# A change to a kernel

A Trainium2 kernel in raw Bass. Each change is traced through the code before it is run; then its result is given, and at the end why.

## The inputs

From the reference program:

~~~python
D_MODEL = 1024
BATCH = 1
SEQ = 256
DEPTH = 2
D_CONV = D_MODEL // 2
D_POOL = D_MODEL // 2
CONV_K = 31
POOL_WINDOWS = (2, 4, 8, 16)
N_POOL_GROUPS = len(POOL_WINDOWS)
POOL_GROUP = D_POOL // N_POOL_GROUPS
POOL_OUT_GROUP = D_MODEL // N_POOL_GROUPS
N_BRANCHES = 2
D_IN = 2 * D_CONV + D_POOL + N_BRANCHES * D_MODEL
N_EXPERT_GROUPS = 4
EXPERTS_PER_GROUP = 8
N_EXPERTS = N_EXPERT_GROUPS * EXPERTS_PER_GROUP
TOP_K = 2
D_EXPERT = D_MODEL // 4
N_MOD = 6
EPS = 1e-6
HEAD_DIM = 64
N_HEADS = D_MODEL // HEAD_DIM
SWA_Q_HEADS = N_HEADS // 2
SWA_KV_HEADS = max(1, SWA_Q_HEADS // 4)
MOBA_HEADS = N_HEADS - SWA_Q_HEADS
SWA_WIDTH = SWA_Q_HEADS * HEAD_DIM
SWA_KV_WIDTH = SWA_KV_HEADS * HEAD_DIM
MOBA_WIDTH = MOBA_HEADS * HEAD_DIM
MIX_WIDTH = SWA_WIDTH + MOBA_WIDTH
IN_COLS = SWA_WIDTH + 2 * SWA_KV_WIDTH + 3 * MOBA_WIDTH
SWA_WINDOW = 128
SWA_BLOCK = 128
MOBA_BLOCK = 256
MOBA_TOPK = 3
MOBA_Q_CHUNK = 128
T5_BUCKETS = 32
T5_MAX_DIST = 128
N_MOD_2 = 9
def setup_inputs(seed=0):
    out = dict(first_inputs(seed))
    for name, value in second_inputs(seed + 1).items():
        if name != "x":
            out[name + "_2"] = value
    return out
def setup_inputs(seed=0):
    import zlib
    import numpy as np
    out = dict(_drawn_inputs(seed))
    spreads = {}
    factors = {'conv_b': 4.547,
     'conv_ln_g': 3.743,
     'conv_ln_b': 7.085,
     'b_conv_out': 5.677,
     'b_router_group': 27.118,
     'b_router_expert': 6.597,
     'mix_b_in_2': 5.396,
     'attn_sinks_2': 4.4,
     'group_gain_2': 7.184,
     'ada_b_2': 2.836}
    for name, (base, spread) in spreads.items():
        noise = np.random.default_rng([zlib.crc32(name.encode()), seed]).standard_normal(out[name].shape)
        drawn = base * np.exp(spread * noise) if base else spread * noise
        out[name] = __import__('jax').numpy.asarray(drawn.astype(out[name].dtype))
    for name, factor in factors.items():
        out[name] = (out[name] * factor).astype(out[name].dtype)
    return out
~~~

## The kernel

This version passes the check below. Parts that the changes do not touch are left out, as marked.

~~~python
import math
from contextlib import ExitStack
import numpy as np
import concourse.bass as bass
from concourse import mybir
F32 = mybir.dt.float32
ALU = mybir.AluOpType
ACT = mybir.ActivationFunctionType
X = mybir.AxisListType.X
P = 128
T = 256
D = 1024
KD = D // P
TH = T // P
# ... lines 15 to 22 left out
GRP = 4
EPG = 8
NE = GRP * EPG
# ... lines 26 to 31 left out
MAX_DIST = 128
NEG = -1e30
UNITS_FF = 2816 // 256
RING = 4
BUF = 3 * KD * 256
# ... lines 37 to 45 stand in the diff
UNITS_1 = 48
ADA_2 = [0, 1, 2, 3] + [6 + 2 * i for i in range(8)]
FFN_2A = [4, 5] + [7 + 2 * i for i in range(8)] + [22]
MIX_2, OUT_2, FFN_2B = [23, 24, 25], [26, 27, 28], 29
UNITS_2 = 40
# ... lines 51 to 54 left out
NR_1 = 92
ROWS_2 = dict(ada=(0, 72), pre=(72, 24), post=(96, 24))
NR_2 = 120
ROWS_3 = dict(q=(0, 4), k=(4, 1), qb=(5, 4), kb=(9, 4), gain=(13, 8))
NR_3 = 21
# ... lines 60 to 66 stand in the diff
def build(nc, a, out, scratch):
    with ExitStack() as ctx:
        def sb(name, shape):
            return ctx.enter_context(nc.sbuf_tensor(name, shape, F32))
        def sem(name):
            return ctx.enter_context(nc.semaphore(name))
# ... lines 73 to 77 left out
        silu = sb("silu", [P, 2, 2, T])
# ... lines 79 to 83 left out
        ident = sb("ident", [P, P])
        ones = sb("ones", [P, P])
# ... lines 86 to 89 left out
        mod = sb("mod", [P, 72])
        gs = sb("gs", [P, KD])
        cvec = sb("cvec", [P, 2 * KD])
        fvec = sb("fvec", [P, KD])
        wr = sb("wr", [P, KD, NL])
        rb = sb("rb", [P, NL])
        vbias = sb("vbias", [P, 640])
        sinks = sb("sinks", [P, SWA])
# ... lines 98 to 104 stand in the diff
            n = int(np.prod(shape))
            v = arena[:, at:at + n]
            if len(shape) == 2:
                v = v.rearrange("p (a b) -> p a b", a=shape[0])
            return v, at + n
        ga, at = carve(0, KD, T)
        gb, at = carve(at, KD, T)
        vpad, at = carve(at, KC, PAD + T)
        cv, at = carve(at, KC, T)
        sg, at = carve(at, KC, T)
        upad, at = carve(at, KC, UPAD + T)
# ... lines 116 to 129 stand in the diff
        va, at = carve(at, TH, P)
        qb, at = carve(at, 4, T)
        kb, at = carve(at, 4, T)
        vb, at = carve(at, TH, 2 * T)
        yT, at = carve(at, KD, T)
        sc, at = carve(at, 4, 384)
        pr, at = carve(at, 4, 384)
        pt, at = carve(at, 2, 384)
# ... lines 138 to 141 left out
        first_in, consts, init_t, init_v, bias_w, bias_r, bias_m, out_s, out_e, fin = (
            sem(n) for n in "first_in consts init_t init_v bias_w bias_r bias_m out_s out_e fin".split())
        arrived, all_in, layer_go = sem("arrived"), sem("all_in"), sem("layer_go")
        cleared = [sem(n) for n in NAMES] + [sem(n) for n in ("act_own", "dve_own", "pool_own", "pe_own")]
        S = Named(**{n: s for n, s in zip(NAMES, cleared)})
        act_own, dve_own, pool_own, pe_own = cleared[-4:]
        block = ctx.enter_context(nc.Block())
        class Own:
# ... lines 150 to 154 left out
            def wait(self):
                self.eng.wait_ge(self.s, self.n)
            def link(self, ins):
                self(ins)
                self.wait()
        def turn(blk, l, unit):
            return l * ((UNITS_1, UNITS_2)[blk] // RING) + (0, L * UNITS_1 // RING)[blk] + unit // RING
        def wait_landed(eng, blk, l, unit, extra=0):
            eng.wait_ge(landed[unit % RING], (turn(blk, l, unit) + extra + 1) * 48)
        def boundary(eng, own, n, clears=False):
            eng.drain().then_inc(arrived, 1)
            if clears:
                eng.wait_ge(arrived, (n + 1) * 4)
                eng.sem_inc(all_in, 1)
# ... lines 169 to 174 left out
        def w3(unit):
            return ring[:, unit % RING, :].rearrange("p (g k n) -> p g k n", g=3, k=KD)
        def wada(unit):
            return ring[:, unit % RING, :].rearrange("p (k n) -> p k n", k=KD)
        def wdown(unit):
            return ring[:, unit % RING, 2 * KD * 256:].rearrange("p (c n) -> p c n", c=2)
# ... lines 181 to 185 left out
        def _(sp):
            def acquire(blk, l, unit, extra=0):
                sp.wait_ge(free[unit % RING], turn(blk, l, unit) + extra + 1)
            def send(unit, dst, src):
                sp.dma_start(dst, src).then_inc(landed[unit % RING], 16)
# ... lines 191 to 318 left out
        def _(pe):
            own = Own(pe, pe_own)
            mm = nc.tensor.matmul
# ... lines 322 to 341 left out
            def vectors(n_a, n_b):
                pe.transpose(ps[:, 4, 0:n_a], stg[0:n_a, 0, :], ident[0:n_a, 0:n_a])
                pe.transpose(ps[:, 4, 128:128 + n_b], stg[0:n_b, 1, :], ident[0:n_b, 0:n_b]).then_inc(S.vec_t, 1)
            def gate_up(unit, banks, n, rhs):
                w = w3(unit)
                for k in range(KD):
                    r = rhs(k)
                    for c in range(2):
                        for g in range(2):
                            last = mm(ps[:, banks + c, g * n:(g + 1) * n], w[:, g, k, c * P:(c + 1) * P], r,
                                      start=(k == 0 and g == 0), stop=(k == KD - 1), skip_group_check=True)
                last.then_inc(S.gu, 1)
            def down(unit, slot, n, out_at, first, final):
                w = wdown(unit)
                for d in range(KD):
                    bank, col, opens = out_at(d)
                    for c in range(2):
                        last = mm(ps[:, bank, col:col + n], w[:, c, d * P:(d + 1) * P],
                                  act[:, slot, c, 0:n], start=(first and c == 0 and opens),
                                  stop=(final and c == 1), skip_group_check=True)
                last.then_inc(S.down, 1)
            def free_after(s, count, unit):
                pe.wait_ge(s, count)
# ... lines 365 to 400 stand in the diff
            pe.wait_ge(consts, 4)
            pe.transpose(ps[:, 4, 0:24], stg[0:24, 0, :], ident[0:24, 0:24]).then_inc(init_t, 1)
            for k in range(KD):
                for hf in range(TH):
                    at = k * T + hf * P
# ... lines 406 to 419 left out
            pe.sem_inc(free[3], 1)
            boundary(pe, own, 0)
            with pe.Fori(0, L) as l:
# ... lines 423 to 425 left out
                for u in range(3):
                    if u:
                        pe.wait_ge(S.ada_mod, u)
                    ada_sum(u, u % 2, 5)
                def ada_later(u):
                    pe.wait_ge(S.ada_mod, u)
                    ada_sum(u, u % 2, 5)
                for i in range(14):
# ... lines 434 to 456 left out
                    if g == 2 or i == 13:
                        pe.wait_ge(S.proj, i + 1)
                        pe.sem_inc(free[unit % RING], 1)
# ... lines 460 to 489 left out
                pe.sem_inc(free[BRANCH_1 % RING], 1)
                pe.wait_ge(S.mix, 4)
                for j in range(4):
# ... lines 493 to 498 left out
                    last.then_inc(S.o_t, 1)
                    if j % 2:
                        pe.wait_ge(S.o_t, j + 1)
                        pe.sem_inc(free[unit % RING], 1)
# ... lines 503 to 511 left out
                for hf in range(TH):
                    for k in range(KD):
                        at = hf * D + k * P
                        last = pe.transpose(ps[:, at // 512, at % 512:at % 512 + P], h[:, k, hf * P:(hf + 1) * P],
                                            ident[:])
# ... lines 517 to 568 stand in the diff
            with pe.Fori(0, L) as l:
                sum_squares(0)
                pe.wait_ge(small[1], (l + 1) * (16 * SMALL_2))
                vectors(NR_2, NR_3)
                for u in range(4):
                    if u:
                        pe.wait_ge(S.ada_mod, u)
                    ada_sum(u, u % 2, 3)
                for f in range(2):
# ... lines 578 to 584 left out
                    def up(unit, extra=0):
                        wait_landed(pe, 1, l, unit, extra)
                        gate_up(unit, 0, T, hk)
                    def dn(unit, slot, count, first=False, final=False):
                        pe.wait_ge(S.act, count)
                        down(unit, slot, T, by_pairs, first, final)
                        free_after(S.down, count, unit)
# ... lines 592 to 595 left out
                    with pe.Fori(0, 2) as i:
                        for j in range(4):
# ... lines 598 to 600 left out
                            if f == 0:
                                pe.wait_ge(S.ada_mod, i * 4 + j + 4)
# ... lines 603 to 613 left out
                    pe.wait_ge(S.ada_mod, 12)
                    def evicted(s, n):
                        pe.wait_ge(s, n)
                    def pair(bank, unit, g, c0):
# ... lines 618 to 620 left out
                        last.then_inc(S.mm, 1)
                    m0, m1, m2 = MIX_2
                    wait_landed(pe, 1, l, m0)
                    for b in range(2):
# ... lines 625 to 629 left out
                        last.then_inc(S.mm, 1)
# ... lines 631 to 634 left out
                    last.then_inc(S.mm, 1)
                    pe.wait_ge(S.mm, 3)
                    pe.sem_inc(free[m0 % RING], 1)
# ... lines 638 to 663 left out
                    for i in range(NH + 3):
                        if i < NH:
                            q, k, _ = head(i)
                            if i >= 2:
                                pe.wait_ge(S.sc, i - 1)
                            mm(ps[:, 4 + i % 2, 0:T], q[:, P:T], k, start=True, stop=True)
                            mm(ps[:, 4 + i % 2, T:384], q[:, 0:P], k[:, 0:P], start=True, stop=True).then_inc(S.S, 1)
                        t = i - 2
                        if 0 <= t < NH:
                            pe.wait_ge(S.p, t + 1)
                            if t >= 2:
                                pe.wait_ge(S.pt, t - 1)
# ... lines 676 to 680 left out
                        if t >= 0:
                            _, _, v = head(t)
                            pe.wait_ge(S.pt, t + 1)
# ... lines 684 to 686 left out
                            bank = t // 2 % 2
                            mm(ps[r:r + HD, bank, 0:T], v(0), pt[:, t % 2, 0:T], start=True, stop=False)
                            mm(ps[r:r + HD, bank, P:T], v(1), pt[:, t % 2, T:384], start=False, stop=True
                               ).then_inc(S.pv, 1)
                    sum_squares(3, 2)
                    for k in range(KD):
                        pe.wait_ge(S.yn, k + 1)
                    for c in range(KD):
# ... lines 695 to 697 left out
                        project(ps[:, 4 + c // 2, c % 2 * T:c % 2 * T + T],
                                lambda k: w3(unit)[:, g, k, c % 2 * P:c % 2 * P + P], lambda k: yT[:, k, :]
                                ).then_inc(S.mm, 1)
                        if c in (3, 5, 7):
                            pe.wait_ge(S.mm, 9 + c + 1)
                            pe.sem_inc(free[unit % RING], 1)
# ... lines 704 to 712 left out
        def _(eng):
            own = Own(eng, act_own)
            act_ = nc.scalar.activation
            def squares(n, src, ready, first, each=1):
                for k in range(KD):
                    if ready is not None:
                        eng.wait_ge(ready, first + k * each)
                    act_(tA[:, k, :], src(k), ACT.Square).then_inc(S.sq, 1)
# ... lines 721 to 724 left out
            def shift(p, at, mods):
                eng.wait_ge(S.ada_mod, mods)
                for k in range(KD):
                    eng.wait_ge(S.hn, KD * p + k + 1)
                    act_(h[:, k, :], h[:, k, :], ACT.Identity, bias=mod[:, at + k:at + k + 1]).then_inc(S.h, 1)
            def xk(k):
                return x[:, k, :]
# ... lines 732 to 760 stand in the diff
            act_(fvec[:], ps[:, 4, 16:24], ACT.Identity).then_inc(init_v, 1)
            eng.wait_ge(bias_w, 1)
            eng.dma_start(scratch, ga.rearrange("p k t -> p (k t)")[0:NH, 0:384]).then_inc(bias_r, 16)
            eng.wait_ge(bias_r, 16)
            toeplitz = bass.AP(scratch.tensor, 0, [[1, P], [384, NH], [1, T]])
            eng.dma_start(ring[:, 3, 0:NH * T].rearrange("p (h t) -> p h t", h=NH), toeplitz).then_inc(bias_r, 16)
            boundary(eng, own, 0)
            with eng.Fori(0, L) as l:
# ... lines 769 to 776 left out
                for pair in range(2):
                    eng.wait_ge(S.proj, 5 + pair)
                    eng.wait_ge(S.upad, 1)
                    act_(upad[:, 2 * pair:2 * pair + 2, UPAD:], ps[:, pair, :].rearrange("p (c t) -> p c t", c=2),
                         ACT.Identity).then_inc(S.ev, 1)
# ... lines 782 to 786 left out
                for c in range(KC):
                    eng.wait_ge(S.lnc, c + 1)
                    act_(sg[:, c, :], cv[:, c, :], ACT.Square).then_inc(S.lnq, 1)
                eng.wait_ge(S.ln2, 1)
                act_(std[:, 0:T], ps[:, 7, 0:T], ACT.Sqrt, bias=eps[:, 0:1], scale=1.0 / DC).then_inc(S.lnd, 1)
# ... lines 792 to 798 left out
                for j in range(4):
                    eng.wait_ge(S.ht_t, j + 1)
                    act_(tA.rearrange("p k t -> p (k t)")[:, j * 512:(j + 1) * 512], ps[:, j, :], ACT.Identity
                         ).then_inc(S.ht, 1)
                eng.wait_ge(S.log, 1)
# ... lines 804 to 826 stand in the diff
            boundary(eng, own, L + 1)
            with eng.Fori(0, L) as l:
                squares(0, xk, None, 0)
                root(0)
                shift(0, 0, 3)
                for f in range(2):
# ... lines 833 to 841 left out
                    eng.wait_ge(S.down, UNITS_FF * (f + 1))
# ... lines 843 to 852 left out
                    for n, (dst, c0, bank, name) in enumerate(tiles):
                        eng.wait_ge(S.mm, n + 1)
                        cs = range(1 if name == "k" else 2)
# ... lines 856 to 858 left out
                        last.then_inc(S.qk, 1)
                    for i in range(NH + 3):
                        if i < NH:
                            st = stat[:, i % 4, :]
                            eng.wait_ge(S.nm, i + 1)
# ... lines 864 to 871 left out
                        if 0 <= t < NH:
                            eng.wait_ge(S.T, t + 1)
                            if t >= 2:
                                eng.wait_ge(S.pv, t - 1)
                            act_(pt[:, t % 2, :], ps[:, 6 + t % 2, 0:384], ACT.Identity).then_inc(S.pt, 1)
                        t = i - 3
                        if t >= 0 and t % 2:
                            eng.wait_ge(S.pv, t + 1)
                            act_(yT[:, t // 2, :], ps[:, t // 2 % 2, 0:T], ACT.Identity).then_inc(S.y, 1)
# ... lines 881 to 890 left out
        def _(eng):
            v_ = nc.vector
            own = Own(eng, dve_own)
            def ada_unit(blk, l, unit, n, slot, cond, extra=0):
                wait_landed(eng, blk, l, unit, extra)
# ... lines 896 to 907 left out
            def ada_mod(n, bias_at, bank):
# ... lines 909 to 920 left out
            def product(slot, banks, n, count):
                eng.wait_ge(S.sil, count)
                if not isinstance(count, int) or count >= 3:
                    eng.wait_ge(S.down, count - 2)
                v_.tensor_tensor(act[:, slot, :, 0:n], silu[:, slot, :, 0:n], ps[:, banks:banks + 2, n:2 * n],
                                 ALU.mult).then_inc(S.act, 1)
# ... lines 927 to 949 left out
            with eng.Fori(0, L) as l:
# ... lines 951 to 971 left out
                def conv(c):
                    own(v_.tensor_scalar(cv[:, c, :], vpad[:, c, 0:T], vB[:, c:c + 1],
                                         row(vA, ROWS_1, "conv_b", c), ALU.mult, ALU.add))
                    for j in range(1, TAPS):
                        own.wait()
# ... lines 977 to 1006 left out
                for c in range(KC):
                    v_.tensor_tensor(cv[:, c, :], cv[:, c, :], rstd[:, 0:T], ALU.mult).then_inc(S.lnz, 1)
# ... lines 1009 to 1013 left out
                eng.wait_ge(S.ada_mod, 6)
                for j in range(KD):
                    eng.wait_ge(S.o_t, j // 2 + 1)
# ... lines 1017 to 1021 left out
                eng.wait_ge(S.ada_mod, 7)
# ... lines 1023 to 1028 left out
                gmax, gsum, gmin = rt[:, 92:94], rt[:, 94:96], rt[:, 96:98]
                m1, c1, m2, c2 = (rt[:, 98 + 2 * i:100 + 2 * i] for i in range(4))
                wa, wb = rt[:, 106:108], rt[:, 108:110]
                og = rt[:, 112:120].rearrange("p (h n) -> p h n", h=TH)
                o1, o2, tin, cand = (rt[:, 120 + 16 * i:136 + 16 * i].rearrange("p (h n) -> p h n", h=TH)
                                     for i in range(4))
# ... lines 1035 to 1045 stand in the diff
                    own.link(v_.tensor_tensor(tmp, values, wide(top, n), ALU.is_equal))
                    for hf in range(TH):
                        own(v_.scalar_tensor_tensor(tmp[:, hf, :], tmp[:, hf, :], -64.0, iota[:, 0:n],
                                                    ALU.mult, ALU.add))
                    own.wait()
# ... lines 1051 to 1053 left out
                    own.wait()
                    own.link(v_.tensor_copy(dst, tmp))
                eng.wait_ge(S.log_t, 1)
                for hf in range(TH):
                    own(v_.tensor_tensor(lg[:, hf, :], ps[:, 4, hf * NL:(hf + 1) * NL], rb[:], ALU.add))
                own.wait()
                own.link(v_.tensor_reduce(gmax, lg[:, :, 0:GRP], X, ALU.max))
# ... lines 1061 to 1071 stand in the diff
                own.link(v_.scalar_tensor_tensor(tin, o1, -3e38, tin, ALU.mult, ALU.add))
# ... lines 1073 to 1141 stand in the diff
            for k in range(KD):
                v_.scalar_tensor_tensor(x[:, k, :], x[:, k, :], fvec[:, k:k + 1], rstd[:, 0:T], ALU.mult, ALU.mult)
            boundary(eng, own, L + 1, clears=True)
            with eng.Fori(0, L) as l:
                def mod2(n):
                    ada_mod(n, 0, 3)
                def post(n, j, factor, gate_at, ready=None):
# ... lines 1149 to 1152 left out
                    for k in range(KD):
                        v_.scalar_tensor_tensor(h[:, k, :], ps[:, 4 + k // 2, k % 2 * T:k % 2 * T + T],
                                                gs[:, k:k + 1], rstd[:, 0:T], ALU.mult, ALU.mult
                                                ).then_inc(S.post, 1)
# ... lines 1157 to 1163 left out
                eng.wait_ge(S.ada_mod, 3)
                normalize(0, 0, 8, vA[:, 72:80])
                for f in range(2):
# ... lines 1167 to 1184 left out
                    eng.wait_ge(S.qk, 3)
# ... lines 1186 to 1188 left out
                    last.then_inc(S.vv, 1)
                    for hf in range(TH):
                        eng.wait_ge(S.mm, 8 + hf)
                        v_.tensor_tensor(vb[:, hf, :], ps[:, 3 * (1 - hf), :], vbias[:, P:], ALU.add
                                         ).then_inc(S.vv, 1)
                    for i in range(NH + 1):
                        if i < NH:
                            st = stat[:, i % 4, :]
                            bank = ps[:, 4 + i % 2, :]
# ... lines 1198 to 1200 left out
                            v_.scalar_tensor_tensor(sc[:, i % 4, T:384], bank[:, T:384], HD ** -0.5,
                                                    bias[:, i, P:T], ALU.mult, ALU.add).then_inc(S.sc, 1)
                            eng.wait_ge(S.sc, i + 1)
# ... lines 1204 to 1210 left out
                            last.then_inc(S.nm, 1)
# ... lines 1212 to 1223 left out
                    for k in range(KD):
                        v_.scalar_tensor_tensor(yT[:, k, :], yT[:, k, :], row(vB, ROWS_3, "gain", k),
                                                rstd[:, k // 4 * T:k // 4 * T + T], ALU.mult, ALU.mult
                                                ).then_inc(S.yn, 1)
# ... lines 1228 to 1230 left out
        def _(eng):
            g_ = nc.gpsimd
# ... lines 1233 to 1236 left out
            own.wait()
# ... lines 1238 to 1250 left out
            with eng.Fori(0, L) as l:
                g_.memset(upad[:, :, 0:UPAD], 0.0).then_inc(S.upad, 1)
# ... lines 1253 to 1256 left out
                src = upad
                for s in range(KC):
                    dst = (w1, w2)[s % 2]
                    own.wait()
                    own(g_.tensor_tensor(dst[:, s:, 1 << s:], src[:, s:, 1 << s:], src[:, s:, 0:UPAD + T - (1 << s)],
                                         ALU.add))
                    src = dst
                own.wait()
                for g, w in enumerate(WINDOWS):
                    s = (w1, w2)[g % 2]
                    own(g_.tensor_tensor(w1[:, g, UPAD:2 * UPAD], s[:, g, UPAD:2 * UPAD], invc[:, g, :], ALU.mult))
                    own(g_.tensor_scalar(w1[:, g, 2 * UPAD:], s[:, g, 2 * UPAD:], 1.0 / w, 1.0, ALU.mult, ALU.mult))
                own.wait()
                g_.tensor_tensor(w1[:, :, UPAD:], w1[:, :, UPAD:], upad[:, :, UPAD:], ALU.subtract
                                 ).then_inc(S.pooled, 1)
                for j in range(4):
# ... lines 1273 to 1280 stand in the diff
                for n in range(3):
                    for k in range(KD):
                        eng.wait_ge(S.post, KD * n + k + 1)
                        g_.tensor_tensor(x[:, k, :], x[:, k, :], h[:, k, :], ALU.add).then_inc(S.xp, 1)
                boundary(eng, own, l + L + 2)
# ... lines 1286 to 1317 left out
~~~

## The check

Each version is built for the chip and then run in the instruction-level simulator with its race detector on. The run must end, and the outputs must be finite and agree with the reference within bounds. A version can fail by a data race, a semaphore race, a deadlock, NaN or inf, wrong values, a read of memory that it has not written, or a refusal by the build. The simulator fills memory that was never written with NaN and refuses most reads of bytes that still belong to an earlier tile.

## Change 1, to the kernel above

~~~diff
--- before.py
+++ after.py
@@ -37,9 +37,8 @@
 COLS = 768
 AC = COLS // P
 ARENA = 10560
-SLOTS = 2 * T
-NARROW = 64
-HGW = SLOTS + T
+WINDOWS_MAX = T // P
+SLOTS = GRP * P
 ADA_1 = [0, 1, 2, 4, 6, 8, 10, 12]
 WIN_1 = [3, 5, 7, 9, 11]
 BRANCH_1, OUT_1, EXPERT_1 = 13, [14, 15], 16
@@ -60,7 +59,7 @@
 SMALL_1, SMALL_2 = 13, 14
 NAMES = ("vec_t vec ada_acc ada_sum ada_mod sq sum std rstd hn h proj ev v conv ln1 lnc lnq ln2 lnd lnr lnz lns "
          "upad pooled yb_t yb ya_t ya mix o_t xm log_t log ada_part lexp pad ht_t ht sel rank route gath_t gath "
-         "wt_t wt yt_t yt gu sil act down yev scat xe mm qk vv S sc nm e p T pt pv y yn post xp end").split()
+         "gt_t gt cs_t cs gu sil act at_t at down yg sc_t xs xe mm qk vv S sc nm e p T pt pv y yn post xp end").split()
 class Named(dict):
     def __getattr__(self, name):
         return self[name]
@@ -98,7 +97,8 @@
         rt = sb("rt", [P, 664])
         iota = sb("iota", [P, SLOTS])
         before = sb("before", [P, P])
-        starts = ctx.enter_context(nc.sbuf_tensor("starts", [1, NE + 1], mybir.dt.int32))
+        most = ctx.enter_context(nc.sbuf_tensor("most", [1, 1], mybir.dt.int32))
+        cslot = sb("cslot", [P, WINDOWS_MAX, NE])
         stat = sb("stat", [P, 4, 8])
         ps = ctx.enter_context(nc.psum_tensor("ps", [P, 8, 512], F32))
         def carve(at, *shape):
@@ -116,14 +116,16 @@
         w1, at = carve(at, KC, UPAD + T)
         w2, at = carve(at, KC, UPAD + T)
         assert at <= ARENA
-        hg, at = carve(0, KD, HGW)
-        gsel, w_at = carve(at, TH, SLOTS)
-        wsel, _ = carve(w_at, TH, SLOTS)
-        yg, at = carve(at, KD, HGW)
-        wselT, at = carve(at, SLOTS // P, T)
+        hg, at = carve(0, WINDOWS_MAX, KD * SLOTS)
+        hg = hg.rearrange("p w (k s) -> p w k s", k=KD)
+        gsel, _ = carve(at, WINDOWS_MAX, TH * SLOTS)
+        gsel = gsel.rearrange("p w (h s) -> p w h s", h=TH)
+        yg, at = carve(at, WINDOWS_MAX, D)
+        gselT, at = carve(at, WINDOWS_MAX, GRP * T)
+        gselT = gselT.rearrange("p w (g t) -> p w g t", g=GRP)
+        actT, at = carve(at, 2, WINDOWS_MAX * 2 * P)
+        actT = actT.rearrange("p s (w c n) -> p s w c n", w=WINDOWS_MAX, c=2)
         assert at <= ARENA + 2 * KD * T
-        gsel2, _ = carve(w_at + TH * SLOTS, TH, SLOTS)
-        ytok, _ = carve(0, SLOTS // P, D)
         htok = tA.rearrange("p k t -> p (k t)").rearrange("p (h d) -> p h d", h=TH)
         qa, at = carve(0, 4, T)
         ka, at = carve(at, 1, T)
@@ -365,36 +367,66 @@
                 pe.sem_inc(free[unit % RING], 1)
             def by_pairs(d):
                 return 4 + d // 2, d % 2 * T, d % 2 == 0
-            def experts(l, n):
-                narrow = n == NARROW
-                def up(unit, extra, slot, e, acted=None):
-                    at = pe.value_load(starts[0:1, bass.ds(e, 1)], min_val=0, max_val=SLOTS)
-                    if acted is not None:
-                        pe.wait_ge(S.act, acted)
-                    wait_landed(pe, 0, l, unit, extra)
-                    gate_up(unit, 2 * slot, n, lambda k: hg[:, k, bass.ds(at, n)])
-                def dn(unit, slot, e):
+            def experts(l, nw):
+                def up(e, k0, k1):
+                    unit = EXPERT_1 + e
+                    if k0 == 0:
+                        wait_landed(pe, 0, l, unit)
+                        need = e - 1 if nw == 1 else e
+                        if need > 0:
+                            pe.wait_ge(S.act, need)
+                    g = e // EPG
+                    for k in range(k0, k1):
+                        for w in range(nw):
+                            last = mm(ps[:, e % 2 if nw == 1 else w, :], hg[:, w, k, g * P:(g + 1) * P],
+                                      w3(unit)[:, 0:2, k, :], start=(k == 0), stop=(k == KD - 1))
+                    if k1 == KD:
+                        last.then_inc(S.gu, 1)
+                def turn_act(e):
                     pe.wait_ge(S.act, e + 1)
-                    place = (lambda d: (4 + slot, d * n, d == 0)) if narrow else by_pairs
-                    down(unit, slot, n, place, True, True)
+                    if e:
+                        pe.wait_ge(S.at, e)
+                    if e % EPG == 0 and e:
+                        pe.wait_ge(S.xs, 4 * (e // EPG))
+                    for w in range(nw):
+                        for c in range(2):
+                            last = pe.transpose(ps[:, 2, (2 * w + c) * P:(2 * w + c + 1) * P],
+                                                act[:, e % 2, w, c * P:(c + 1) * P], ident[:])
+                    last.then_inc(S.at_t, 1)
+                def down_slots(e):
+                    unit = EXPERT_1 + e
+                    pe.wait_ge(S.at, e + 1)
+                    if e % EPG == 0 and e:
+                        pe.wait_ge(S.yg, e // EPG)
+                    for w in range(nw):
+                        for c in range(2):
+                            for n in range(2):
+                                last = mm(ps[:, 4 + 2 * w + n, :], actT[:, e % 2, w, c, :],
+                                          wdown(unit)[:, c, n * 512:(n + 1) * 512],
+                                          start=(e % EPG == 0 and c == 0), stop=(e % EPG == EPG - 1 and c == 1))
+                    last.then_inc(S.down, 1)
                     free_after(S.down, e + 1, unit)
-                up(EXPERT_1, 0, 0, 0)
-                up(EXPERT_1 + 1, 0, 1, 1)
-                dn(EXPERT_1, 0, 0)
-                for e in range(1, 3):
-                    up(EXPERT_1 + e + 1, 0, (e + 1) % 2, e + 1, e)
-                    if not narrow:
-                        pe.wait_ge(S.yev, e)
-                    elif e >= 2:
-                        pe.wait_ge(S.yev, e - 1)
-                    dn(EXPERT_1 + e, e % 2, e)
-                with pe.Fori(0, (NE - 4) // 4) as i:
-                    for j in range(4):
-                        up(EXPERT_1 + 4 + j, i, j % 2, i * 4 + 4 + j, i * 4 + 3 + j)
-                        pe.wait_ge(S.yev, i * 4 + (2 if narrow else 3) + j)
-                        dn(EXPERT_1 + 3 + j, (3 + j) % 2, i * 4 + 3 + j)
-                pe.wait_ge(S.yev, NE - 2 if narrow else NE - 1)
-                dn(EXPERT_1 + NE - 1, (NE - 1) % 2, NE - 1)
+                def scatter(g):
+                    pe.wait_ge(S.yg, g + 1)
+                    for p in range(4):
+                        if 4 * g + p >= 2:
+                            pe.wait_ge(S.xs, 4 * g + p - 1)
+                        for c in range(2):
+                            for w in range(nw):
+                                at = (2 * p + c) * P
+                                last = mm(ps[:, 3 - p % 2, c * T:(c + 1) * T], yg[:, w, at:at + P],
+                                          gselT[:, w, g, :], start=(w == 0), stop=(w == nw - 1))
+                        last.then_inc(S.sc_t, 1)
+                up(0, 0, KD)
+                for e in range(NE):
+                    if e + 1 < NE:
+                        up(e + 1, 0, KD // 2)
+                    turn_act(e)
+                    if e + 1 < NE:
+                        up(e + 1, KD // 2, KD)
+                    down_slots(e)
+                    if e % EPG == EPG - 1:
+                        scatter(e // EPG)
             for b in free[:3]:
                 pe.sem_inc(b, 1)
             pe.wait_ge(first_in, 16 * 7)
@@ -517,52 +549,47 @@
                         if k % 4 == 3:
                             last.then_inc(S.ht_t, 1)
                 pe.wait_ge(S.sel, 1)
-                chose = rt[:, 400:464].rearrange("p (h n) -> p h n", h=TH)
-                mm(ps[:, 4, 0:NE], before[:], chose[:, 0, :], start=True, stop=True)
-                mm(ps[:, 4, NE:2 * NE], before[:], chose[:, 1, :], start=True, stop=False)
-                mm(ps[:, 4, NE:2 * NE], ones[:], chose[:, 0, :], start=False, stop=True)
-                mm(ps[:, 4, 2 * NE:3 * NE], ones[:], chose[:, 0, :], start=True, stop=False)
-                mm(ps[:, 4, 2 * NE:3 * NE], ones[:], chose[:, 1, :], start=False, stop=True).then_inc(S.rank, 1)
+                og = rt[:, 112:120].rearrange("p (h n) -> p h n", h=TH)
+                mm(ps[:, 4, 0:GRP], before[:], og[:, 0, :], start=True, stop=True)
+                mm(ps[:, 4, GRP:2 * GRP], before[:], og[:, 1, :], start=True, stop=False)
+                mm(ps[:, 4, GRP:2 * GRP], ones[:], og[:, 0, :], start=False, stop=True)
+                mm(ps[:, 4, 2 * GRP:3 * GRP], ones[:], og[:, 0, :], start=True, stop=False)
+                mm(ps[:, 4, 2 * GRP:3 * GRP], ones[:], og[:, 1, :], start=False, stop=True).then_inc(S.rank, 1)
+                def gather(nw):
+                    for w in range(nw):
+                        for g in range(GRP):
+                            for hf in range(TH):
+                                last = pe.transpose(ps[:, 6 + g // 2, g % 2 * T + hf * P:g % 2 * T + (hf + 1) * P],
+                                                    gsel[:, w, hf, g * P:(g + 1) * P], ident[:])
+                        last.then_inc(S.gt_t, 1)
+                        for k in range(KD):
+                            n = w * KD + k
+                            if n >= 4:
+                                pe.wait_ge(S.gath, n - 3)
+                            for hf in range(TH):
+                                last = mm(ps[:, k % 4, :], htok[:, hf, k * P:(k + 1) * P], gsel[:, w, hf, :],
+                                          start=(hf == 0), stop=(hf == TH - 1))
+                            last.then_inc(S.gath_t, 1)
+                        pe.wait_ge(S.gt, 2 * w + 2)
+                    pe.wait_ge(S.cs_t, 1)
+                    for w in range(nw):
+                        for g in range(GRP):
+                            for hf in range(TH):
+                                at = w * NE + g * EPG
+                                last = mm(ps[:, 4, at:at + EPG], gsel[:, w, hf, g * P:(g + 1) * P],
+                                          rt[:, 184 + hf * EPG:184 + (hf + 1) * EPG], start=(hf == 0),
+                                          stop=(hf == TH - 1))
+                    last.then_inc(S.cs, 1)
+                    pe.wait_ge(S.gath, KD * nw)
                 pe.wait_ge(S.ht, 4)
                 pe.wait_ge(S.route, 1)
-                for k in range(KD):
-                    if k >= 4:
-                        pe.wait_ge(S.gath, k - 3)
-                    for hf in range(TH):
-                        last = mm(ps[:, k % 4, :], htok[:, hf, k * P:(k + 1) * P], gsel[:, hf, :],
-                                  start=(hf == 0), stop=(hf == TH - 1))
-                    last.then_inc(S.gath_t, 1)
-                pe.wait_ge(S.route, 2)
-                for blk in range(SLOTS // P):
-                    for hf in range(TH):
-                        last = pe.transpose(ps[:, 6 + blk // 2, blk % 2 * T + hf * P:blk % 2 * T + (hf + 1) * P],
-                                            wsel[:, hf, blk * P:(blk + 1) * P], ident[:])
-                last.then_inc(S.wt_t, 1)
-                pe.wait_ge(S.gath, KD)
-                pe.wait_ge(S.pad, 1)
-                pe.wait_ge(S.wt, 2)
-                most = pe.value_load(starts[0:1, NE:NE + 1], min_val=0, max_val=T)
-                with pe.If(most > NARROW):
-                    experts(l, T)
+                fullest = pe.value_load(most[0:1, 0:1], min_val=0, max_val=T)
+                with pe.If(fullest > P):
+                    gather(2)
+                    experts(l, 2)
                 with pe.Else():
-                    experts(l, NARROW)
-                pe.wait_ge(S.yev, NE)
-                for blk in range(SLOTS // P):
-                    for d in range(KD):
-                        j = 2 * blk + d // 4
-                        if d % 4 == 0 and blk >= 2:
-                            pe.wait_ge(S.yt, j - 3)
-                        last = pe.transpose(ps[:, j % 4, d % 4 * P:(d % 4 + 1) * P], yg[:, d, blk * P:(blk + 1) * P],
-                                            ident[:])
-                        if d % 4 == 3:
-                            last.then_inc(S.yt_t, 1)
-                for blk in range(SLOTS // P):
-                    for d in range(KD):
-                        pe.wait_ge(S.yt, 2 * blk + 1 + d // 4)
-                        bank, col, opens = by_pairs(d)
-                        last = mm(ps[:, bank, col:col + T], ytok[:, blk, d * P:(d + 1) * P], wselT[:, blk, :],
-                                  start=(blk == 0 and opens), stop=(blk == SLOTS // P - 1), skip_group_check=True)
-                last.then_inc(S.scat, 1)
+                    gather(1)
+                    experts(l, 1)
                 boundary(pe, own, l + 1)
             sum_squares(0)
             boundary(pe, own, L + 1)
@@ -732,29 +759,34 @@
             def gate_silu(slot, banks, n, count):
                 eng.wait_ge(S.gu, count)
                 act_(silu[:, slot, :, 0:n], ps[:, banks:banks + 2, 0:n], ACT.Silu).then_inc(S.sil, 1)
-            def experts(n):
-                narrow = n == NARROW
-                def store(slot, e, count):
-                    at = eng.value_load(starts[0:1, bass.ds(e, 1)], min_val=0, max_val=SLOTS)
-                    eng.wait_ge(S.down, count)
-                    if not isinstance(e, int) or e:
-                        eng.wait_ge(S.yev, e)
-                    if narrow:
-                        src = ps[:, 4 + slot, :].rearrange("p (d n) -> p d n", d=KD)
-                    else:
-                        src = ps[:, 4:8, :].rearrange("p b (d n) -> p (b d) n", d=2)
-                    act_(yg[:, :, bass.ds(at, n)], src, ACT.Identity).then_inc(S.yev, 1)
-                gate_silu(0, 0, n, 1)
-                for j in range(2):
-                    gate_silu(1 - j, 2 * (1 - j), n, 2 + j)
-                    store(j, j, 1 + j)
-                with eng.Fori(1, (NE - 2) // 2) as i:
+            def gather(nw):
+                for w in range(nw):
+                    eng.wait_ge(S.gt_t, w + 1)
                     for j in range(2):
-                        gate_silu(1 - j, 2 * (1 - j), n, i * 2 + 2 + j)
-                        store(j, i * 2 + j, i * 2 + 1 + j)
-                gate_silu(1, 2, n, NE)
-                store(0, NE - 2, NE - 1)
-                store(1, NE - 1, NE)
+                        act_(gselT[:, w, 2 * j:2 * j + 2, :], ps[:, 6 + j, :].rearrange("p (g t) -> p g t", g=2),
+                             ACT.Identity).then_inc(S.gt, 1)
+                    for k in range(KD):
+                        eng.wait_ge(S.gath_t, w * KD + k + 1)
+                        act_(hg[:, w, k, :], ps[:, k % 4, :], ACT.Identity).then_inc(S.gath, 1)
+            def experts(nw):
+                def silu_slots(e):
+                    eng.wait_ge(S.gu, e + 1)
+                    for w in range(nw):
+                        last = act_(silu[:, e % 2, w, :], ps[:, e % 2 if nw == 1 else w, 0:256], ACT.Silu)
+                    last.then_inc(S.sil, 1)
+                silu_slots(0)
+                for e in range(NE):
+                    eng.wait_ge(S.at_t, e + 1)
+                    act_(actT[:, e % 2, 0:nw], ps[:, 2, 0:nw * 256].rearrange("p (w c n) -> p w c n", w=nw, c=2),
+                         ACT.Identity).then_inc(S.at, 1)
+                    if e + 1 < NE:
+                        silu_slots(e + 1)
+                    if e % EPG == EPG - 1:
+                        eng.wait_ge(S.down, e + 1)
+                        for w in range(nw):
+                            last = act_(yg[:, w, :].rearrange("p (n m) -> p n m", n=2), ps[:, 4 + 2 * w:6 + 2 * w, :],
+                                        ACT.Identity)
+                        last.then_inc(S.yg, 1)
             eng.wait_ge(init_t, 1)
             act_(cvec[:], ps[:, 4, 0:16], ACT.Silu).then_inc(init_v, 1)
             eng.wait_ge(init_v, 1)
@@ -804,23 +836,14 @@
                 act_(rt[:, 80:88], rt[:, 72:80], ACT.Exp).then_inc(S.lexp, 1)
                 eng.wait_ge(S.log, 2)
                 act_(rt[:, 90:92], rt[:, 88:90], ACT.Exp).then_inc(S.lexp, 1)
-                for k in range(KD):
-                    eng.wait_ge(S.gath_t, k + 1)
-                    act_(hg[:, k, 0:SLOTS], ps[:, k % 4, :], ACT.Identity).then_inc(S.gath, 1)
-                eng.wait_ge(S.wt_t, 1)
-                for j in range(2):
-                    act_(wselT.rearrange("p b t -> p (b t)")[:, j * 512:(j + 1) * 512], ps[:, 6 + j, :], ACT.Identity
-                         ).then_inc(S.wt, 1)
-                most = eng.value_load(starts[0:1, NE:NE + 1], min_val=0, max_val=T)
-                with eng.If(most > NARROW):
-                    experts(T)
+                eng.wait_ge(S.route, 1)
+                fullest = eng.value_load(most[0:1, 0:1], min_val=0, max_val=T)
+                with eng.If(fullest > P):
+                    gather(2)
+                    experts(2)
                 with eng.Else():
-                    experts(NARROW)
-                eng.wait_ge(S.yt_t, 1)
-                for j in range(2 * SLOTS // P):
-                    eng.wait_ge(S.yt_t, j + 1)
-                    act_(ytok.rearrange("p b d -> p (b d)")[:, j * 512:(j + 1) * 512], ps[:, j % 4, :], ACT.Identity
-                         ).then_inc(S.yt, 1)
+                    gather(1)
+                    experts(1)
                 boundary(eng, own, l + 1)
             squares(0, xk, None, 0)
             root(0)
@@ -1035,11 +1058,9 @@
                 cm8 = rt[:, 184:200].rearrange("p (h n) -> p h n", h=TH)
                 cg = rt[:, 200:208].rearrange("p (h n) -> p h n", h=TH)
                 sel = rt[:, 208:272].rearrange("p (h g e) -> p h g e", h=TH, g=GRP)
-                ma, mb_, mab = (rt[:, 272 + 64 * i:336 + 64 * i].rearrange("p (h n) -> p h n", h=TH)
-                                for i in range(3))
-                pos = rt[:, 464:528].rearrange("p (h n) -> p h n", h=TH)
-                sa, sb_ = rt[:, 528:560], rt[:, 560:560 + 48]
-                pa, pb_ = rt[:, 608:610], rt[:, 610:612]
+                rank = rt[:, 272:280].rearrange("p (h n) -> p h n", h=TH)
+                slot = rt[:, 280:280 + 2 * WINDOWS_MAX].rearrange("p (w h) -> p w h", h=TH)
+                r1, r2 = rt[:, 290:292], rt[:, 292:294]
                 def wide(v, n):
                     return v.unsqueeze(2).to_broadcast([P, TH, n])
                 def first_of(dst, values, top, c, tmp, n):
@@ -1061,11 +1082,28 @@
                 v_.tensor_tensor(dg.rearrange("p (h n) -> p h n", h=TH), lg[:, :, 0:GRP], wide(gmax, GRP),
                                  ALU.subtract).then_inc(S.log, 1)
                 first_of(og, lg[:, :, 0:GRP], gmax, gmin, cg, GRP)
+                eng.sem_inc(S.sel, 1)
                 for hf in range(TH):
                     for g in range(GRP):
                         own(v_.tensor_scalar(sel[:, hf, g, :], lg[:, hf, GRP + g * EPG:GRP + (g + 1) * EPG],
                                              og[:, hf, g:g + 1], None, ALU.mult))
-                own.wait()
+                eng.wait_ge(S.rank, 1)
+                own(v_.tensor_reduce(rt[:, 296:297], ps[:, 4, 2 * GRP:3 * GRP], X, ALU.max))
+                own.link(v_.tensor_tensor(rank, ps[:, 4, 0:2 * GRP].rearrange("p (h n) -> p h n", h=TH), og, ALU.mult))
+                own(v_.tensor_copy(most[0:1, 0:1], rt[0:1, 296:297]))
+                own.link(v_.tensor_reduce(r1, rank, X, ALU.add))
+                own.link(v_.tensor_tensor(rank, og, iota[:, 0:GRP].unsqueeze(1).to_broadcast([P, TH, GRP]), ALU.mult))
+                own.link(v_.tensor_reduce(r2, rank, X, ALU.add))
+                own.link(v_.scalar_tensor_tensor(r2, r2, float(P), r1, ALU.mult, ALU.add))
+                for w in range(WINDOWS_MAX):
+                    own.link(v_.tensor_scalar(slot[:, w, :], r1, float(P), -8192.0 if w == 0 else 8192.0,
+                                              ALU.is_ge, ALU.mult))
+                    own.link(v_.scalar_tensor_tensor(slot[:, w, :], r2, -float(P) * w - (8192.0 if w else 0.0),
+                                                     slot[:, w, :], ALU.add, ALU.add))
+                for w in range(WINDOWS_MAX):
+                    for hf in range(TH):
+                        last = v_.tensor_scalar(gsel[:, w, hf, :], iota[:], slot[:, w, hf:hf + 1], None, ALU.is_equal)
+                last.then_inc(S.route, 1)
                 own.link(v_.tensor_reduce(tin, sel.rearrange("p h g e -> p h e g"), X, ALU.add))
                 own.link(v_.tensor_reduce(m1, tin, X, ALU.max))
                 first_of(o1, tin, m1, c1, cand, EPG)
@@ -1073,69 +1111,54 @@
                 own.link(v_.tensor_reduce(m2, tin, X, ALU.max))
                 v_.tensor_tensor(d2, m2, m1, ALU.subtract).then_inc(S.log, 1)
                 first_of(o2, tin, m2, c2, cand, EPG)
-                grid = [P, TH, GRP, EPG]
-                for m, o in ((ma, o1), (mb_, o2)):
-                    own(v_.tensor_tensor(m.rearrange("p h (g e) -> p h g e", g=GRP), o.unsqueeze(2).to_broadcast(grid),
-                                         og.unsqueeze(3).to_broadcast(grid), ALU.mult))
-                own.wait()
-                v_.tensor_tensor(mab, ma, mb_, ALU.add).then_inc(S.sel, 1)
                 eng.wait_ge(S.lexp, 2)
                 own.link(v_.tensor_reduce(gsum, eg.rearrange("p (h n) -> p h n", h=TH), X, ALU.add))
                 own.link(v_.scalar_tensor_tensor(wa, e2, 1.0, gsum, ALU.add, ALU.mult))
                 own.link(v_.reciprocal(wa, wa))
                 own.link(v_.tensor_tensor(wb, wa, e2, ALU.mult))
-                eng.wait_ge(S.rank, 1)
-                counts = ps[:, 4, 2 * NE:3 * NE]
-                steps = [rt[:, 612:660], rt[:, 560:608]]
-                for t in steps:
-                    own(v_.memset(t[:, 0:16], 0.0))
-                own.link(v_.tensor_copy(steps[0][:, 16:48], counts))
-                for i in range(5):
-                    src, dst = steps[i % 2], steps[1 - i % 2]
-                    own.link(v_.tensor_tensor(dst[:, 16:48], src[:, 16:48], src[:, 16 - (1 << i):48 - (1 << i)],
-                                              ALU.add))
-                own(v_.tensor_reduce(rt[:, 660:661], counts, X, ALU.max))
-                own.link(v_.tensor_tensor(sa, steps[1][:, 16:48], counts, ALU.subtract))
-                own(v_.tensor_copy(starts[0:1, 0:NE], sa[0:1, :]))
-                own(v_.tensor_copy(starts[0:1, NE:NE + 1], rt[0:1, 660:661]))
-                own.link(v_.tensor_tensor(pos, ps[:, 4, 0:2 * NE].rearrange("p (h n) -> p h n", h=TH),
-                                          sa.unsqueeze(1).to_broadcast([P, TH, NE]), ALU.add))
-                for m, p in ((ma, pa), (mb_, pb_)):
-                    own.link(v_.tensor_tensor(m, m, pos, ALU.mult))
-                    own.link(v_.tensor_reduce(p, m, X, ALU.add))
                 for hf in range(TH):
-                    own.link(v_.tensor_scalar(wsel[:, hf, :], iota[:], pa[:, hf:hf + 1], None, ALU.is_equal))
-                    last = v_.scalar_tensor_tensor(gsel[:, hf, :], iota[:], pb_[:, hf:hf + 1], wsel[:, hf, :],
-                                                   ALU.is_equal, ALU.add)
+                    own.link(v_.tensor_scalar(cm8[:, hf, :], o1[:, hf, :], wa[:, hf:hf + 1], None, ALU.mult))
+                    last = v_.scalar_tensor_tensor(cm8[:, hf, :], o2[:, hf, :], wb[:, hf:hf + 1], cm8[:, hf, :],
+                                                   ALU.mult, ALU.add)
                     if hf == 0:
                         own(last)
-                last.then_inc(S.route, 1)
-                eng.wait_ge(S.route, 1)
-                for hf in range(TH):
-                    own.link(v_.tensor_scalar(gsel2[:, hf, :], iota[:], pb_[:, hf:hf + 1], wb[:, hf:hf + 1],
-                                              ALU.is_equal, ALU.mult))
-                    own.link(v_.tensor_scalar(wsel[:, hf, :], iota[:], pa[:, hf:hf + 1], wa[:, hf:hf + 1],
-                                              ALU.is_equal, ALU.mult))
-                    last = v_.tensor_tensor(wsel[:, hf, :], wsel[:, hf, :], gsel2[:, hf, :], ALU.add)
-                    if hf == 0:
-                        own(last)
-                last.then_inc(S.route, 1)
-                def experts(n):
-                    for e in range(2):
-                        product(e, 2 * e, n, e + 1)
-                    with eng.Fori(1, NE // 2) as i:
-                        for j in range(2):
-                            product(j, 2 * j, n, i * 2 + j + 1)
-                most = eng.value_load(starts[0:1, NE:NE + 1], min_val=0, max_val=T)
-                with eng.If(most > NARROW):
-                    experts(T)
+                last.then_inc(S.cs_t, 1)
+                def experts(nw):
+                    eng.wait_ge(S.cs, 1)
+                    own.link(v_.tensor_copy(cslot[:, 0:nw, :], ps[:, 4, 0:nw * NE].rearrange("p (w n) -> p w n", w=nw)))
+                    def weigh(e):
+                        eng.wait_ge(S.sil, e + 1)
+                        if e >= 2:
+                            eng.wait_ge(S.at_t, e - 1)
+                        for w in range(nw):
+                            last = v_.scalar_tensor_tensor(act[:, e % 2, w, :], silu[:, e % 2, w, :],
+                                                           cslot[:, w, e:e + 1],
+                                                           ps[:, e % 2 if nw == 1 else w, 256:512],
+                                                           ALU.mult, ALU.mult)
+                        last.then_inc(S.act, 1)
+                    for e in range(NE + 1):
+                        if e < NE:
+                            weigh(e)
+                        if e and e % EPG == 0:
+                            g = e // EPG - 1
+                            for p in range(4):
+                                eng.wait_ge(S.sc_t, 4 * g + p + 1)
+                                if g:
+                                    eng.wait_ge(S.xs, 4 * g + p - 3)
+                                for c in range(2):
+                                    k = 2 * p + c
+                                    last = v_.scalar_tensor_tensor(x[:, k, :], ps[:, 3 - p % 2, c * T:(c + 1) * T],
+                                                                   mod[:, 40 + k:41 + k], x[:, k, :],
+                                                                   ALU.mult, ALU.add)
+                                    if c == 0:
+                                        own(last)
+                                last.then_inc(S.xs, 1)
+                eng.wait_ge(S.ada_mod, 8)
+                fullest = eng.value_load(most[0:1, 0:1], min_val=0, max_val=T)
+                with eng.If(fullest > P):
+                    experts(2)
                 with eng.Else():
-                    experts(NARROW)
-                eng.wait_ge(S.scat, 1)
-                eng.wait_ge(S.ada_mod, 8)
-                for k in range(KD):
-                    v_.scalar_tensor_tensor(x[:, k, :], ps[:, 4 + k // 2, k % 2 * T:k % 2 * T + T],
-                                            mod[:, 40 + k:41 + k], x[:, k, :], ALU.mult, ALU.add)
+                    experts(1)
                 boundary(eng, own, l + 1, clears=True)
             invert(0)
             eng.wait_ge(S.rstd, 1)
@@ -1273,8 +1296,6 @@
                     eng.wait_ge(S.ya, 2 * j + 2)
                     g_.tensor_tensor(ga[:, 2 * j:2 * j + 2, :], ga[:, 2 * j:2 * j + 2, :], gb[:, 2 * j:2 * j + 2, :],
                                      ALU.add).then_inc(S.mix, 1)
-                eng.wait_ge(S.o_t, 4)
-                g_.memset(hg[:, :, SLOTS:], 0.0).then_inc(S.pad, 1)
                 boundary(eng, own, l + 1)
             boundary(eng, own, L + 1)
             with eng.Fori(0, L) as l:
~~~

### Trace

1. Hunks in order.
- Constants: `SLOTS` stays 512, `WINDOWS_MAX` = 2.
- `NAMES`: drops wt_t, wt, yt_t, yt, yev, scat; adds gt_t, gt, cs_t, cs, at_t, at, yg, sc_t, xs.
- Buffers: `starts` becomes `most`, `cslot` is new; `hg`, `gsel`, `yg`, `gselT`, `actT` are recarved.
- PE: `experts` is unrolled over 32 experts (banks 0-7); ranking is over 4 groups in bank 4; new `gather`.
- ACT: new `gather` and `experts`, branching on `most`.
- DVE: slots and `gsel` per window, `cm8` weights, `weigh`, x updated per group.
- Pool: the pad memset and its `o_t` wait go.

2. Space. Nine names replace six. `cslot` adds 256 bytes per partition, `starts` gives back about 128. In the routing, `rt` reaches column 296 of 664. Growth is small.

3. Arena, in floats: `hg` 0-8192, `gsel` 8192-10240, `yg` 8192-10240 (the `gsel, _` keeps `at`), `gselT` 10240-12288, `actT` 12288-13312, limit 14656. Does `yg` destroy `gsel`? ACT first writes `yg` after `S.down` reaches 8. PE's last `gsel` reads are the `cs` matmuls, earlier in PE order, and the Trainium skill's TensorE page states that matmuls start and complete in program order. The overlap is ordered.

4. Does `gsel` or `gselT` land on live first-half data? Floats 8192-10552 held the end of `upad`, then `w1` and `w2`. Pool finishes with them before `S.pooled`, PE consumes the pooled result before the output projection, and DVE builds `gsel` only after `log_t`. They are dead.

5. The tail past ARENA = 10560 holds two KD*T buffers. Block 2's carve sums to 10496, so the tail is kept apart from it. The old `yg` and `wselT` also ran to 13312, but `wselT` came after all gather evictions; the new `gselT` is written before all the gather matmuls have read `htok` (= `tA`). If the buffer at 10560-12608 is `tA`, `htok` is overwritten; if it is `h`, it is dead, since the transposes precede `S.ht`. The lines defining `h` and `tA` are left out. `gselT` ends at 12288, inside the first buffer, and `actT`, which crosses into the second, is written only after gather. The printed lines show no fault here, but this place stays a residual risk.

6. Routing. `first_of` ends with `own.link`, so `og` is complete before `eng.sem_inc(S.sel, 1)`. PE puts three groups in bank 4 columns 0:4, 4:8, 8:12; each closes before the next start clears bits, and clearing leaves the data. DVE's `lg` reads of bank 4 were linked earlier. The removed `own.wait()` after the `sel` writes: later `own.link` calls wait on the cumulative count before `tin` reads `sel`. This closes.

7. Slots by hand. Token in group 2 with rank 5: r2 = 261; window 0 gives 261, window 1 gives 261-128-8192, no match. Rank 130: r2 = 386; window 0 gives 386-8192; window 1 gives 386-128-8192+8192 = 258, which is group 2, slot 2. Correct. `most` is copied from column 296 after a link and completes before the `r1` link returns, hence before `S.route`. PE and ACT load it after that wait; DVE loads after its own links. A count of 128 gives ranks to 127, so one window suffices.

8. `gsel` has four writes with an increment only on the last. Is the first covered? The PSUM page calls the VectorE queue strict FIFO and completion fires with the instruction, so the last increment follows the others.

9. Gather. Transposes fill banks 6 and 7; ACT adds 2 to `gt` per window, and PE waits `2*w+2` (2, then 4) before reuse. Matmul n waits `gath` n-3 from n = 4, bank n%4; n = 15 waits 12. ACT waits `gt_t` first, which PE signals before the matmuls, so no cycle. `cs` waits `cs_t`; DVE reaches it needing only `lexp` 2, which ACT issues before gather. `cm8` occupies `rt[:, 184:200]`, matching `184 + hf * EPG`; the hf 0 result is owned and awaited by the hf 1 link. Empty slots get 0.

10. Up, one window: bank e%2; e = 2 waits `act` 1, so bank 0's silu and weigh reads are done. Two windows: bank w, e waits `act` e. The right operand is [P,2,256] against 512 output columns, one bank; whether the builder minds the extra dimension is not stated. `cslot` is linked, and `weigh` has one PSUM input, which is legal. Silu slot e%2: `gu` e+1 follows PE's wait on `act` at least e-1, so the earlier read is finished.

11. Activation transposes use bank 2, columns to 512. e = 1 waits `at` 1. `act` slot reuse waits `at_t` e-1; `actT` slot reuse is behind `down` e-1 through PE order. Down writes banks 4+2w+n, accumulating over eight experts with start only at e%8 = 0, c = 0. Bank 4's `cslot` read precedes `act` 1, which precedes down 0. At e = 8 it waits `yg` 1.

12. Does the group end deadlock? At e = 7 PE finishes up(8), turn_act(7) and down(7), then scatter(0) waits `yg` 1. ACT does at(7), silu(8), then sees `down` 8 and writes `yg`. Scatter p = 2 waits `xs` 1; DVE first does weigh(8), needing `sil` 9 and `at_t` 7, both already supplied. Then `xs` rises, and turn_act(8) waits `xs` 4. At e = 31 there is no up; DVE's trip 32 drains group 3. No cycle.

13. Scatter banks are 3, 2, 3, 2. g = 1, p = 0 waits `xs` 3, the last bank-3 read; p = 1 waits 4. Bank 2's transpose copy was awaited by `at` e+1. x for group g waits `xs` 4g+p-3, the same pair one group back; `mod` is behind `ada_mod` 8. Group sums reproduce the weighted expert outputs.

14. Ring: static unit 16+e gives turn l*12+unit//4, equal to the old `extra` arithmetic; every unit still frees once after `down`. Pool no longer touches `hg`, whose pad is gone.

15. No fault follows from printed lines. The riskiest access is `gselT` over the arena tail, closed against known buffers by the dead `w2` and only consistent with, not proved by, a dead `h`. Next is the shared `yg`/`gsel`, closed by `eng.wait_ge(S.down, e + 1)`. The forecast is a pass.

Verdict before the run: it passes the check (chance of passing: 77 in 100).

### Result

The version deadlocked.

~~~text
DeadlockException: Deadlock detected!
simulate(): machine quiescent with 52 timeline(s) still parked — deadlock:
  core 0 I-3036: parked on SemWait { wait: SyncWait { sync_type: semaphore, id: 173, ant_name: Some("act"), wait_mode: sem_ge_imm, wait_value: Some(1), wait_reg: None }, receive_overhead_ns: 29 }
  core 0 I-5694: parked on SemWait { wait: SyncWait { sync_type: semaphore, id: 174, ant_name: Some("at_t"), wait_mode: sem_ge_imm, wait_value: Some(1), wait_reg: None }, receive_overhead_ns: 8 }
[cut]
~~~

## Trying a fix

I-3036, by its place in the handshake PE's wait, needs `act` 1; I-5694 is ACT's wait in `experts` for `at_t` 1, which PE's `turn_act(0)` gives only after `act` 1. So DVE never finishes `weigh(0)`; its line is cut from the message. Both branches are traced by one Python object, and `own.wait()` waits for `own.n`. In DVE, `experts(2)` makes 17 `own` calls: one `cslot` link and 16 for x. The Else body then traces `experts(1)`, whose `cslot` link waits for a count including those 17 skipped increments, likely one each in the left-out lines of `Own`. No engine supplies them. The added `own` calls inside `experts` set this off; the old one had none. Each branch must start from the same count. Both make 17 calls, so restoring it at Else suffices; PE and ACT call no `own` there.

~~~diff
--- before.py
+++ after.py
@@ -1155,8 +1155,10 @@
                                 last.then_inc(S.xs, 1)
                 eng.wait_ge(S.ada_mod, 8)
+                own_before = own.n
                 fullest = eng.value_load(most[0:1, 0:1], min_val=0, max_val=T)
                 with eng.If(fullest > P):
                     experts(2)
                 with eng.Else():
+                    own.n = own_before
                     experts(1)
                 boundary(eng, own, l + 1, clears=True)
~~~

With the count restored, the Else link waits for increments that its own path makes, so `cslot`, `weigh(0)` and `act` 1 follow. Either branch ends 17 above the saved count, so later waits agree. No space or semaphore is added. The risk is a fault hidden behind the deadlock: `gselT` over the arena tail whose owner is left out, or a race in the x updates. The handshakes recounted here close, which favours a pass. Chance of passing: 80 in 100.

The patched version passed the check.

The pass confirms the count restored at `Else` as the cure: each branch now waits for increments that its own path makes, and nothing of the change or of its overlap is given up. That `Own` counts one per call was a guess at left-out lines. No other printed branch pair calls `own`. The run does not show whether both branches executed, and the patched version was not run on a chip.

## Why change 1 failed

The count lives in Python: it advances while code is emitted for both arms, although a run executes one. Before the change both arms on DVE held only `product`, which never uses `own`.

The rule comes from the code. On a chip (not run) the wait is equally unsatisfiable, a cause of hangs the Trainium skill's debugging page names.

The trace in hindsight. Step 10 went wrong with "`cslot` is linked", which assumed that the link is met in either branch. Step 9 had also stopped at `cs` waiting on `cs_t`, and no step looked at the value that the link waits for. Tracing the second arm as Python emits it, after the first, would have shown that value. Step 15's forecast of a pass fell with it: its list of residual risks did not include the count.

Step 12 concluded "No cycle", which holds, but it began at e = 7 and took the earlier `weigh` calls as done. A deadlock needs no cycle when a count is unreachable.

The `gselT` residue of step 5 is no second fault shown by any run: the patched version keeps those carve lines and passed.

To carry over. When a change puts calls to a helper that counts semaphore increments in Python inside both arms of a runtime `If`/`Else`, compare each wait value in the second arm with the increments made before the branch plus those of that arm alone. Where waits after the branch use the same count, check also that it matches the increments made, whichever arm ran.
